# A change to a kernel

A Trainium2 kernel in Tile. Each change is traced through the code before it is run; then its result is given, and at the end why.

## The inputs

From the reference program:

~~~python
D_MODEL = 1024
BATCH = 1
SEQ = 1024
DEPTH = 1
CTX_LEN = 256
GRID_W = 64
CHUNK = 128
ROWS_PER_CHUNK = CHUNK // GRID_W
MIX_W = D_MODEL
S5_W = D_MODEL // 4
GM_W = MIX_W - S5_W
GM_HEAD_DIM = 128
GM_HEADS = GM_W // GM_HEAD_DIM
S5_GROUP = 16
S5_GROUPS = S5_W // S5_GROUP
S5_STATE = 64
IN_COLS = S5_W + 2 * GM_W
N_EXPERTS = 16
CAPACITY_FACTOR = 2
D_FF = 2816
ALPHA = (2.0 * DEPTH) ** 0.25
BETA = (8.0 * DEPTH) ** -0.25
LN_EPS = 1e-6
kernel_name = 'hybrid_gmlp_s5_ecmoe_prefix_dit_block'
_first_inputs = setup_inputs
_narrow_inputs = setup_inputs
~~~

The reference program's inputs, by name, type and shape:

~~~text
x: float32 [1, 1024, 1024]
c: float32 [1, 1024]
ctx: float32 [1, 256, 1024]
c_ctx: float32 [1024]
w_ada: float32 [1, 1024, 6144]
b_ada: float32 [1, 6144]
w_in: float32 [1, 1024, 1792]
gm_ws: float32 [1, 6, 128, 128]
gm_bs: float32 [1, 6, 128]
s5_a_re: float32 [1, 2, 16, 64]
s5_a_im: float32 [1, 2, 16, 64]
s5_log_step: float32 [1, 2, 16]
s5_b_re: float32 [1, 2, 16, 64, 16]
s5_b_im: float32 [1, 2, 16, 64, 16]
s5_c_re: float32 [1, 2, 16, 16, 64]
s5_c_im: float32 [1, 2, 16, 16, 64]
s5_d: float32 [1, 16, 16]
s5_w_glu: float32 [1, 256, 256]
s5_b_glu: float32 [1, 256]
w_out: float32 [1, 1024, 1024]
ln1_g: float32 [1, 1024]
ln1_b: float32 [1, 1024]
w_router: float32 [1, 1024, 16]
moe_w_gate: float32 [1, 16, 1024, 2816]
moe_w_up: float32 [1, 16, 1024, 2816]
moe_w_down: float32 [1, 16, 2816, 1024]
ln2_g: float32 [1, 1024]
ln2_b: float32 [1, 1024]
~~~

## The kernel

This version passes the check below. Parts that the changes do not touch are left out, as marked.

~~~python
import collections
import itertools
import math
from contextlib import ExitStack
import concourse.bass as bass
import concourse.tile as tile
from concourse import mybir
from concourse._compat import with_exitstack
F32 = mybir.dt.float32
F32R = mybir.dt.float32r
BF = mybir.dt.bfloat16
I32 = mybir.dt.int32
AF = mybir.ActivationFunctionType
OP = mybir.AluOpType
PSUM = bass.MemoryType.PSUM
D = 1024
SEQ = 1024
NT = SEQ // 128
E = 16
DFF = 2816
ALPHA = 2.0 ** 0.25
LN_EPS = 1e-6
MAGIC = 12582912.0
PI = math.pi
PPE = 33
PULL0 = 9
PULL1 = 1
PULL2 = 4.5
AHEAD = 3
NH = 4
NR = 1
FREE = 0, 4, 0, 2, 0, 0, 1, 1
FREE2 = 1
LASTMM = (0, 0), (0, 1), (1, 0), (1, 1), (2, 0), (3, 0), (2, 1), (3, 1)
STEPS = 3
WAIT = 20
LATE = 494, 509, 513, 517, 521, 523
FINAL = 508, 510, 512, 514, 516, 518, 520, 522, 525, 526
SPREAD = 28
WHOLE = 0, 2, 4, 6, 10, 12, 16, 18, 514, 517, 520, 523, 525, 526, 527
SMALL = [("ident", 128), ("combo", 130), ("before", 128), ("cc", 16), ("b_ada", 48), ("gm_bs", 6), ("b_glu", 2),
         ("w_router", 128), ("dcol", 8), ("id2", 16), ("tidx", 8), ("pidx", 1), ("slots", 128)]
LAG = 1, 2, 3, 4
HOLD = 0
EARLY = 2
HDVE = (1,)
MDVE = ()
START = "a0 a1 a2 a3 a4 a5 x0 a6 a7 w0 x1 x2 p w1".split()
PULLA = 2
CARRY = 0.0
HSACT = 1, 1, 1, 1, 1, 1, 1, 1
HMACT = 1, 1, 1, 1, 1, 1, 1, 1
ADAT = 0, 4
WO3 = 0
WODVE = 0, 1, 2, 3
UDRAIN = 4
GPOOL = 1
PULLS = 2
W8 = 6
W9 = 8
N1 = 0
XB = 3
def bc(ap, shape):
    return ap.to_broadcast(shape)
class S5:
    def __init__(self, nc, pool, psum, psum_tr, ident, id2, dcol):
        self.nc, self.ps, self.ptr = nc, psum, psum_tr
        self.ident, self.id2, self.dcol = ident, id2, dcol
        self.half = [pool, pool]
    def more(self, pool):
        self.half[1] = pool
    def t(self, name, *shape, tag=None, q=0):
        return self.half[q % 2].tile([128, *shape], F32, name=name, tag=tag or name)
    def exp(self, out, x, w):
        nc, v = self.nc, self.nc.vector
        xc, n, r, p = w[:, 0], w[:, 1], w[:, 2], w[:, 3]
        v.tensor_scalar(xc, x, -88.0, 88.3, op0=OP.max, op1=OP.min)
        v.tensor_scalar(n, xc, 1.4426950408889634, MAGIC, op0=OP.mult, op1=OP.add)
        v.tensor_scalar(n, n, -MAGIC, None, op0=OP.add)
        v.scalar_tensor_tensor(r, n, -0.693359375, xc, op0=OP.mult, op1=OP.add)
        v.scalar_tensor_tensor(r, n, 2.12194440e-4, r, op0=OP.mult, op1=OP.add)
        v.tensor_scalar(p, r, 1.0 / 5040, None, op0=OP.mult)
# ... lines 83 to 87 left out
    def cmul(self, o, a, b, t, v):
        v.tensor_tensor(t[0], a[0], b[0], OP.mult)
        v.tensor_tensor(t[1], a[1], b[1], OP.mult)
        v.tensor_tensor(t[2], a[0], b[1], OP.mult)
        v.tensor_tensor(t[3], a[1], b[0], OP.mult)
        v.tensor_tensor(o[0], t[0], t[1], OP.subtract)
        v.tensor_tensor(o[1], t[2], t[3], OP.add)
    def powers(self, out, base, n, t, sq, v):
# ... lines 96 to 100 left out
        while k < n:
            nxt = (sq[0][:, :, i:i + 1], sq[1][:, :, i:i + 1])
            self.cmul(nxt, cur, cur, [x[:, :, 0:1] for x in t], v)
            m = min(k, n - k)
            self.cmul([o[:, :, k:k + m] for o in out], [o[:, :, 0:m] for o in out],
                      [bc(x, [128, 16, m]) for x in nxt], [x[:, :, 0:m] for x in t], v)
            cur, k, i = nxt, k + m, i + 1
            yield
        return cur
    def flip(self, out, src, n, order, v):
        for c in range(2):
            o = out[c].rearrange("p (q d r) k -> p q d r k", q=4, d=2)
            s = src[c].rearrange("p (q d r) k -> p q d r k", q=4, d=2)
            for d in range(2):
                x = s[:, :, d, :, 0:n]
                v.tensor_copy(o[:, :, d], x if order[d] > 0 else x[:, :, :, ::-1])
    def load(self, src):
        self.par = self.t("par", 4, 160, tag="z0").rearrange("p a b -> p (a b)")
        self.nc.sync.dma_start(self.par[:, 0:560], src[:, 0:560])
    def load_c(self, src):
        self.pc = self.t("pc", 2, 256).rearrange("p a b -> p (a b)")
        self.nc.sync.dma_start(self.pc, src[:, 560:1072])
# ... lines 123 to 127 left out
        def parts(o, n, b):
            return [scr[:, o + 16 * b * i:o + 16 * b * (i + 1)].rearrange("p (a b) -> p a b", b=b) for i in range(n)]
# ... lines 130 to 228 left out
    def tmps(self, *shape):
        n = math.prod(shape)
        x = [self.t(f"tmp{i}", 320)[:, 0:n] for i in range(2)]
        if len(shape) == 3:
            return [y.rearrange("p (a b c) -> p a b c", a=shape[0], b=shape[1]) for y in x]
        return [y.rearrange("p (a b) -> p a b", a=shape[0]) for y in x]
# ... lines 235 to 248 left out
    def lift_b(self, q):
        c = slice(4 * q, 4 * q + 4)
        sh = [128, 4, 8, 16]
        self.bl = [self.t(f"bl{i}", 4, 8, 16, tag=f"bp{i}", q=q) for i in range(2)]
        yield from self.cmul2(self.bl, [bc(x[:, c, :, None], sh) for x in self.pb],
                              [bc(x[:, c, None, :], sh) for x in self.bb])
        for i in range(2):
            for gp in range(2):
                rows = slice(64 * gp, 64 * gp + 64)
                self.nc.vector.tensor_scalar(self.bz[i][rows, :, 16 * gp:16 * gp + 16], self.bb[i][rows, c],
                                             -1.0 if i else 1.0, None, op0=OP.mult)
    def turn_b(self):
        blT = [self.t(f"blT{i}", 4, 128) for i in range(2)]
        for i in range(2):
            ps = self.ptr()
            for k in range(4):
                self.nc.tensor.transpose(ps[:, k * 128:(k + 1) * 128], self.bl[i][:, k].rearrange("p j h -> p (j h)"),
                                         self.ident)
            self.nc.scalar.activation(blT[i].rearrange("p c x -> p (c x)"), ps, AF.Copy)
        return blT
    def lift_c(self, q):
        c = slice(4 * q, 4 * q + 4)
        sh = [128, 4, 9, 16]
        cri = [self.pc[:, 256 * i:256 * i + 256].rearrange("p (c h) -> p c h", h=16) for i in range(2)]
        self.cx = [self.t(f"cx{i}", 4, 9, 16, q=q) for i in range(2)]
        yield from self.cmul2(self.cx, [bc(x[:, c, :, None], sh) for x in self.pa],
                              [bc(x[:, c, None, :], sh) for x in cri])
    def phasors(self, q):
        c = slice(4 * q, 4 * q + 4)
        sh = [128, 4, 10, 16]
        e = [self.t(f"e{i}", 4, 160, q=q) for i in range(2)]
        yield from self.cmul2([x.rearrange("p c (a b) -> p c a b", a=10) for x in e],
                   [bc(x[:, c, :, None], sh) for x in self.ea], [bc(x[:, c, None, :], sh) for x in self.eb])
        return e
# ... lines 283 to 361 left out
    def read(self, q, u, mm, P, T, cx):
        nc = self.nc
        out = [mm(), mm()]
        for r in range(2):
# ... lines 366 to 369 left out
            for d in range(2):
                cc = d * 2 + r
                for i in range(2):
                    for gp in range(2):
                        rows = slice(gp * 64, gp * 64 + 64)
                        nc.tensor.matmul(o[gp], P[i][rows, cc, :],
                                         cx[i][rows, cc, 1 - d:9 - d, :].rearrange("p b h -> p (b h)"),
                                         start=False, stop=(d == 1 and i == 1))
        return [ps[:, 0:256].rearrange("p (r i h) -> p r i h", r=2, i=8) for ps in out]
@with_exitstack
def block_kernel(ctx: ExitStack, tc: tile.TileContext, a: dict, out: bass.AP):
    nc = tc.nc
    v, act, pe, pool = nc.vector, nc.scalar, nc.tensor, nc.gpsimd
    dram = ctx.enter_context(tc.tile_pool(name="dram", bufs=1, space=bass.MemoryType.DRAM))
    K = ctx.enter_context(tc.tile_pool(name="consts", bufs=1))
    S_ = ctx.enter_context(tc.tile_pool(name="slots", bufs=1))
    ctx.enter_context(tc.manual_schedule())
    pp = tc.tile_pool(name="psum", bufs=1, space=PSUM)
    banks = {"pool": pp.__enter__(), "mm": 2, "sp": 2, "tr": 2, "ac": 1, "rk": 1}
    def bank(name):
        return banks["pool"].tile([128, 512], F32, name=name, bufs=banks[name])
    def mm():
        return bank("mm")
    def trp():
        return bank("tr")
    def acp():
        return bank("ac")
    turn = itertools.cycle(("ac", "rk"))
    def acp2():
        return bank(next(turn))
    x_d = a["x"].rearrange("(t p) d -> t p d", p=128)
    mix_d = dram.tile([NT, 128, 768], F32, name="mix_d")
    n2_d = dram.tile([SEQ, D], F32, name="n2_d")
    tz_d = dram.tile([4, 32, 512], F32, name="tz_d")
    g_d = dram.tile([2, D], F32, name="g_d")
    acc_d = dram.tile([SEQ, D], F32, name="acc_d")
    src = [a["w_ada"][i] for i in range(8)] + [a["w_in"][i] for i in range(3)]
    ada_at, w_at = {}, {0: 9, 1: 10}
    pair = 0
    for h in range(1, 6):
        for i in range(2):
            if h < 4:
                ada_at[pair] = len(src)
                src += [a["w_ada"][8 + 2 * pair], a["w_ada"][9 + 2 * pair]]
                pair += 1
            if h < 5 and i == 0:
                w_at[h + 1] = len(src)
                src.append(a["w_in"][h + 2])
    wo_at = len(src)
    src += [a["w_out"][i] for i in (1, 2, 3, 0)]
    n_pre = len(src)
    seq = []
    for e in range(E):
        for n in range(6):
            g = 2 if n < 5 else 1
            b = e * PPE + n * 6
            seq += [(e, n, "g", j, b + j) for j in range(g)]
            seq += [(e, n, "u", j, b + g + j) for j in range(g)]
            if n:
                seq += [(e, n - 1, "d", j, b - 2 + j) for j in range(2)]
        seq += [(e, 5, "d", 0, e * PPE + 32)]
    queue = [("w", i) for i in range(len(seq))]
    for i, item in zip(LATE, [("l2", 0), *(("acc", i) for i in range(NT // 2)), ("last", 0)]):
        queue.insert(queue.index(("w", i)), item)
    queue = [("gate", i) for i in range(4)] + queue
    load_item = {"w": lambda t, i, eng: eng.dma_start(t, a["w_moe"][seq[i][4]]),
                 "gate": lambda t, i, eng: eng.dma_start(t, a["w_ada"][20 + i])}
    raw = {}
    state = {"next": 0}
    turns = dict.fromkeys(("big", "raw", "wh", "wl"), 0)
    free = collections.deque((S_, f"s{i}") for i in (8, 9, 10, 12))
    held = {}
    def slot(name, kind, shape, dtype=F32):
        first, n = {"big": (0, 8), "raw": (8, 2), "wh": (10, 2), "wl": (12, 2)}[kind]
        i = first + turns[kind] % n
        turns[kind] += 1
        return S_.tile(shape, dtype, name=name, tag=f"s{i}")
    def load_pre(i):
        raw[i] = slot("raw", "big" if i < 8 else "raw", [128, 2048])
        nc.sync.dma_start(raw[i], src[i])
    def load_next(eng=nc.sync):
        i = state["next"]
        if i < n_pre:
            load_pre(i)
        elif i < n_pre + len(queue):
            item = queue[i - n_pre]
            held[item] = pl, tag = free.popleft()
            raw[item] = pl.tile([128, 2048], F32, name="raw", tag=tag)
            load_item[item[0]](raw[item], item[1], eng)
        state["next"] = i + 1
    def load_to(n, eng=nc.sync):
        while state["next"] < n_pre + n:
            load_next(eng)
    sp = K.tile([128, a["small"].shape[1]], F32, name="sp")
    nc.sync.dma_start(sp, a["small"])
    off = {}
    o = 0
    for name, w in SMALL:
        off[name] = sp[:, o:o + w]
        o += w
    ident, combo, before = off["ident"], off["combo"], off["before"]
    bcol = off["b_ada"].rearrange("p (c o) -> p c o", o=1)
    w_r = off["w_router"].rearrange("p (k e) -> p k e", e=E)
    mhalf = K.tile([128, 8], F32, name="mhalf")
    v.memset(mhalf, -0.5)
    def stats(x, st, mv, rstd, w=512):
        for i in range(x.shape[1] // w):
            v.bn_stats(st[:, i], x[:, i * w:(i + 1) * w])
        end_stats(st, mv, rstd)
    def end_stats(st, mv, rstd):
        v.bn_aggr(mv, st)
        pool.tensor_scalar(rstd, mv[:, 1:2], LN_EPS, None, op0=OP.add)
        pool.tensor_tensor(rstd, rstd, mhalf[:, 0:1], OP.pow)
    def open_pool(name, side=None):
        c = tc.tile_pool(name=name, bufs=1, side=side) if side else tc.tile_pool(name=name, bufs=1)
        return c, c.__enter__()
    def close(c):
        c.__exit__(None, None, None)
    def finish_stats(st):
        mv = K.tile([128, 2], F32, name="mv", bufs=3)
        rstd = K.tile([128, 1], F32, name="rstd", bufs=3)
        end_stats(st, mv, rstd)
        return mv, rstd
    def row_stats(x):
        st = K.tile([128, 2, 6], F32, name="st", bufs=3)
        for i in range(2):
            v.bn_stats(st[:, i], x[:, i * 512:(i + 1) * 512])
        return finish_stats(st)
# ... lines 498 to 506 left out
    NI = len(items)
    tok, turned, xm = {}, {}, {}
    def tok_load(i):
        if i >= NI:
            return
        kind, t = items[i]
        xt = X_.tile([128, D], F32, name="xt", bufs=XB)
        nc.sync.dma_start(xt, x_d[t] if kind == "x" else a["ctx"][t * 128:(t + 1) * 128])
        tok[i] = [xt, None]
    def tok_stats(i):
        if i < NI:
            tok[i][1] = row_stats(tok[i][0])
    def tok_norm(i):
        if i < NI:
            xt, (mv, rstd) = tok[i]
            v.tensor_scalar(xt, xt, mv[:, 0:1], rstd, op0=OP.subtract, op1=OP.mult)
    def tok_turn(i):
        if i >= NI:
            return
        xt = tok.pop(i)[0]
        turned[i] = []
        for half in range(2):
            p = trp()
            for c in range(4):
                k = 4 * half + c
                pe.transpose(p[:, c * 128:(c + 1) * 128], xt[:, k * 128:(k + 1) * 128], ident)
            turned[i].append(p)
    def take(i):
        kind, t = items[i]
        s = slice(t % 2 * 128, t % 2 * 128 + 128)
        return [x[:, :, s] for x in xm[kind, t // 2]]
    def tok_mod(i, parts=(0, 1)):
        if i >= NI:
            return
        kind, t = items[i]
        if t % 2 == 0 and 0 in parts:
            xm[kind, t // 2] = [slot(n, "big", [128, 8, 256], F32R) for n in ("xmH", "xmL")]
        mod = mod1[:, :, 0 if kind == "x" else 1]
        hi, lo = take(i)
        for half in parts:
            p = turned[i][half]
            t = X_.tile([128, 4, 128], F32, name="xmt", bufs=2)
# ... lines 549 to 558 left out
    def ada_piece(i, p):
        t = raw.pop(i).rearrange("p (k n) -> p k n", k=8)
        for r in range(2):
            for c in range(4):
                k = 2 * c + r
                pe.matmul(p[32 * c:32 * c + 32], s_t[:, k, :], t[:, k, :], start=(r == 0), stop=(r == 1),
                          tile_position=(0, 32 * c))
    def ada_pair(i, j, pl, tag, bufs):
        p = mm()
        ada_piece(i, p[:, 0:256])
        ada_piece(j, p[:, 256:512])
        rows = pl.tile([128, 512], F32, name="arow", tag=tag, bufs=bufs)
        act.activation(rows, p, AF.Copy)
        return rows
    def conv_w(i, first=8):
        h = slot("wh", "wh", [128, 8, 256], F32R)
        l = slot("wl", "wl", [128, 8, 256], F32R)
        t = raw[i].rearrange("p (k n) -> p k n", k=8)
        act.activation(h, t, AF.Copy)
        for eng, s in ((v, slice(0, first)), (pool, slice(first, 8))):
            if s.start < s.stop:
                eng.tensor_tensor(l[:, s], t[:, s], h[:, s].bitcast(F32), OP.subtract)
        return h, l
    def proj(p, xh, xl, w):
        for k in range(8):
            pe.matmul(p, xh[:, k], w[0][:, k], start=(k == 0), stop=False)
            pe.matmul(p, xh[:, k], w[1][:, k], start=False, stop=False)
            pe.matmul(p, xl[:, k], w[0][:, k], start=False, stop=(k == 7))
    zk = Z_.tile([128, 8, 256], F32, name="zk")
    def z_s5(i):
        kind, t = items[i]
        if kind == "c":
            t += 6
        p = mm()
        proj(p[:, 0:256], *take(i), ws5)
        z = X_.tile([128, 256], F32, name="zs5", bufs=2)
        act.activation(z, p[:, 0:256], AF.Copy)
        pool.dma_start(zk[t * 16:(t + 1) * 16], z)
    def by_group(q, t, s):
        act.activation(t[s], zk.rearrange("p j (g h) -> p g j h", h=16)[s, 4 * q:4 * q + 4, ::-1], AF.Copy)
        return t.rearrange("p g j h -> p g (j h)")
    ctx_done, lat_done = [], []
    ready, driven, built, read = [], [], [], []
    def lifted(q):
        yield from s5.lift_b(q)
        yield from s5.lift_c(q)
        while len(driven) < q:
            yield "pause"
        blT = s5.turn_b()
        e = yield from s5.phasors(q)
        ready.append((e, blT))
        yield from s5.toeplitz(q, act.dma_start, tz_d)
        built.append((s5.T, s5.cx))
    def lift_flow():
# ... lines 613 to 615 left out
        U = A_.tile([128, 16, 160], F32, name="U")
        u.append(U)
        c = slice(96, 128)
        for q2 in range(2):
            zts = [by_group(2 * q2 + q, A_.tile([128, 4, 8, 16], F32, name="zt", tag=f"bp{q}"), c) for q in range(2)]
# ... lines 621 to 628 left out
        for q in range(1, 4):
            while len(read) < q - 1:
                yield "pause"
            yield from lifted(q)
    u = []
    def s5_flow():
        while not lat_done or not u:
            yield "pause"
        U = u[0]
        for q2 in range(2):
            zts = [by_group(2 * q2 + q, H_.tile([128, 4, 8, 16], F32, name="zt", bufs=2), slice(0, 128))
# ... lines 640 to 647 left out
        yk = Z_.tile([128, 8, 256], F32, name="yk", tag="zk")
        yield "pause"
        for q in range(4):
            while len(ready) <= q:
                yield "pause"
            e, blT = ready[q]
# ... lines 654 to 656 left out
            P = s5.P
            yield "pause"
            while len(built) <= q:
                yield "pause"
            r = s5.read(q, U, acp2, P, *built[q])
# ... lines 662 to 667 left out
        G_ = later["G"]
        gT = G_.tile([128, 2, SEQ], F32, name="gT")
        wglu = G_.tile([128, 2, 256], F32, name="wglu")
# ... lines 671 to 689 left out
        for ch, s, p in halves:
            sg = G_.tile([128, 512], F32, name="sg", bufs=4)
# ... lines 692 to 694 left out
        for (ch, s, p), sg in zip(halves, sgs):
            (pool if s.start and GPOOL else v).tensor_tensor(sg, sg, gT[:, ch, s], OP.mult)
        yield "pause"
        for (ch, s, p), sg in zip(halves, sgs):
            act.activation(sH[0][:, ch, s], sg, AF.Copy)
        yield "pause"
        for (ch, s, p), sg in zip(halves, sgs):
            (pool if s.start and GPOOL else v).tensor_tensor(sL[0][:, ch, s], sg, sH[0][:, ch, s].bitcast(F32),
                                                             OP.subtract)
    sH, sL, heads_last, later = [], [], [], {}
    flows = [lift_flow(), s5_flow()]
    left = [0.0]
    def pull(n):
        left[0] = min(left[0], CARRY) + n
        for f in flows[::-1]:
            while left[0] > 0:
                y = next(f, "pause")
                if y == "pause":
                    break
                left[0] -= y or 1.0
# ... lines 715 to 723 left out
    s_t = K.tile([128, 8, 32], F32, name="s_t")
    v.memset(s_t, 0.0)
    act.activation(s_t[:, :, 0:2], off["cc"].rearrange("p (k c) -> p k c", c=2), AF.Silu)
    mod1 = K.tile([128, 16, 2], F32, name="mod1")
    mod2 = K.tile([128, 16], F32, name="mod2")
# ... lines 729 to 733 left out
    ws = W_.tile([128, 6, 128], F32, name="ws")
    def ada_cols(i, rows):
        for c in range(2):
            k = 2 * i + c
            pe.matmul(cols1[:, 2 * k:2 * k + 2], rows[:, c * 128:(c + 1) * 128], combo[:, 0:2], start=True, stop=True)
    rows = []
    for i in range(8):
        p = mm()
        ada_piece(i, p[:, 0:256])
        rows.append(X_.tile([128, 256], F32, name="arow", tag="xmt", bufs=2))
# ... lines 744 to 763 left out
    live, stored = {}, []
    def head_a(h, t):
        p = mm()
        proj(p[:, 0:256], *take(t + 2), wc)
        uv = W_.tile([128, 256], F32, name="uv", bufs=LAG[3] + 2)
        st = W_.tile([128, 8], F32, name="hst", bufs=4)
        if HSACT[t]:
            act.activation(uv[:, 128:256], p[:, 128:256], AF.Gelu_apprx_tanh, accum_out=st[:, 0:1])
            act.activation(uv[:, 0:128], p[:, 0:128], AF.Gelu_apprx_tanh)
            pool.tensor_scalar(st[:, 1:2], st[:, 0:1], -1.0 / 128, None, op0=OP.mult)
        else:
            act.activation(uv, p[:, 0:256], AF.Gelu_apprx_tanh)
        live[h, t] = [uv, st]
    def head_s(h, t):
        uv, st = live[h, t]
        x = uv[:, 128:256]
        if HSACT[t]:
            act.activation(W_.tile([128, 128], BF, name="hjunk"), x, AF.Square, bias=st[:, 1:2], scale=1.0,
# ... lines 782 to 787 left out
        mv = W_.tile([128, 2], F32, name="hmv", bufs=3)
# ... lines 789 to 792 left out
    def head_n(h, t):
        uv, st = live[h, t]
        act.activation(uv[:, 128:256], uv[:, 128:256], AF.Identity, scale=st[:, 3:4], bias=st[:, 4:5])
    def head_p(h, t):
        p = bank("sp")
        pe.matmul(p[:, 0:128], ws[:, h, :], live[h, t][0][:, 128:256], start=True, stop=True)
        live[h, t].append(p)
    def head_m(h, t):
        uv, _, p = live.pop((h, t))
        u, x = uv[:, 0:128], uv[:, 128:256]
        if HMACT[t]:
            act.activation(x, p[:, 0:128], AF.Identity, bias=off["gm_bs"][:, h:h + 1], scale=1.0)
            pool.tensor_tensor(u, u, x, OP.mult)
        else:
            v.scalar_tensor_tensor(u, p[:, 0:128], off["gm_bs"][:, h:h + 1], u, op0=OP.add, op1=OP.mult)
        stored.append((mix_d[t, :, h * 128:(h + 1) * 128], u))
    units = [(h, t) for h in range(6) for t in range(NT)]
    NU = len(units)
    def unit(i):
        if i < NU:
            head_a(*units[i])
        for f, lag in zip((head_s, head_n, head_p), LAG):
            if 0 <= i - lag < NU:
                f(*units[i - lag])
        if stored:
            act.dma_start(*stored.pop(0))
        if 0 <= i - LAG[3] < NU:
            head_m(*units[i - LAG[3]])
    arows = {}
    def ada_a(n):
        arows[n] = ada_pair(ada_at[n], ada_at[n] + 1, H_, "arow", 1)
        load_next()
        load_next()
# ... lines 826 to 843 left out
    def conv_wo(i):
        t = raw[wo_at + i].rearrange("p (k n) -> p k n", k=2)
        wo_slots.append([(S_, f"s{(turns['big'] + n) % 8}") for n in range(2)])
        h, l = [slot(n, "big", [128, 2, D], F32R) for n in ("woH", "woL")]
        if i in WODVE:
            v.tensor_copy(h, t)
        else:
            act.activation(h, t, AF.Copy)
        v.tensor_tensor(l, t, h.bitcast(F32), OP.subtract)
        k = 2 * ((i + 1) % 4)
        wo[k] = h[:, 0], l[:, 0]
        wo[k + 1] = h[:, 1], l[:, 1]
    loaded = {}
    def b_load(t):
        ml = B_.tile([128, 768], F32, name="ml", bufs=2)
        nc.sync.dma_start(ml, mix_d[t])
        xt = B_.tile([128, D], F32, name="xr", bufs=3)
        nc.sync.dma_start(xt, x_d[t])
        loaded[t] = ml, xt
    mixT = {}
    def b_tr(t):
        ml = loaded[t][0]
        mh = B_.tile([128, 6, 128], F32R, name="mh", bufs=2)
        mL = B_.tile([128, 6, 128], F32R, name="mL", bufs=2)
        for c0, n in ((0, 4), (4, 2)):
            p = trp()
            for c in range(n):
                pe.transpose(p[:, c * 128:(c + 1) * 128], ml[:, (c0 + c) * 128:(c0 + c + 1) * 128], ident)
            x = p[:, 0:n * 128].rearrange("p (c k) -> p c k", c=n)
            act.activation(mh[:, c0:c0 + n], x, AF.Copy)
            v.tensor_tensor(mL[:, c0:c0 + n], x, mh[:, c0:c0 + n].bitcast(F32), OP.subtract)
        mixT[t] = mh, mL
    def b_mm(t, half, between=None):
# ... lines 877 to 880 left out
        for i, k in enumerate((2, 3, 4, 5, 6, 7, 0, 1)):
            xh, xl = (sH[0][:, k, s], sL[0][:, k, s]) if k < 2 else (mh[:, k - 2], mL[:, k - 2])
            wh, wl = wo[k]
            if between and i <= LAG[3] + 1:
                between(i)
            pe.matmul(p, xh, wh[:, n], start=(i == 0), stop=False)
# ... lines 887 to 932 left out
    for i in range(NT, NU):
# ... lines 934 to 936 left out
        unit(i)
        if h < 4 and t in ADAT:
            ada_a(n_ada)
            n_ada += 1
        if n_ada - 1 in arows and t - 1 in ADAT:
            ada_b(n_ada - 1)
        if t == 2 and h + 1 < 6:
            wn = conv_w(w_at[h + 1])
            load_next()
# ... lines 946 to 950 left out
        if len(read) == 4 and not later:
# ... lines 952 to 955 left out
            g1row = B_.tile([128, D], F32, name="g1row")
            nc.sync.dma_start(g1row, bc(g_d[0:1], [128, D]))
        if h == 5 and t > LAG[3]:
            b_load(t - LAG[3] - 1)
    def last_units(k):
        unit(NU + k)
        if NT + k - LAG[3] - 1 < 3:
            b_load(NT + k - LAG[3] - 1)
# ... lines 964 to 973 left out
    R_ = ctx.enter_context(tc.tile_pool(name="route", bufs=1))
    pb2, B2_ = open_pool("phaseB2")
    aff = K.tile([128, NT, E], F32, name="aff")
    rank = K.tile([128, NT, E], F32, name="rank")
    aux = K.tile([128, NT, E, 5], BF, name="aux")
    ones1 = K.tile([128, 1], BF, name="ones1")
    v.memset(ones1, 1.0)
    w_rm = B2_.tile([128, 8, E], F32, name="w_rm")
# ... lines 982 to 985 left out
    shift_r = B2_.tile([1, E], F32, name="shift_r")
    v.tensor_copy(shift_r, p[0:1, 0:E])
    ones32 = B2_.tile([1, 128], F32, name="ones32")
# ... lines 989 to 993 left out
    def b_res(t, half, p):
        if half == 0:
            live_r[t] = [B_.tile([128, D], F32, name="r", bufs=2), None]
            st = K.tile([128, 2, 6], F32, name="st", bufs=3)
# ... lines 998 to 1006 left out
    def b_ln(t, store=True):
        r, (mv, rstd) = live_r[t]
        v.scalar_tensor_tensor(r, r, mv[:, 0:1], l1g, op0=OP.subtract, op1=OP.mult)
        v.scalar_tensor_tensor(r, r, rstd, l1b, op0=OP.mult, op1=OP.add)
        act.activation(accst[:, t % 2], r, AF.Copy, scale=ALPHA)
        if store:
            b_store(t)
        live_r[t][1] = row_stats(r)
    def b_store(t):
        act.dma_start(acc_d[t * 128:(t + 1) * 128], accst[:, t % 2])
    def b_norm(t):
        r, (mv, rstd) = live_r.pop(t)
        n2 = B2_.tile([128, D], F32, name="n2", bufs=2)
        v.tensor_scalar(n2, r, mv[:, 0:1], rstd, op0=OP.subtract, op1=OP.mult)
        nc.sync.dma_start(n2_d[t * 128:(t + 1) * 128], n2)
        live_n[t] = n2
    def mod_experts(out, p, k, dve):
        if dve:
            v.tensor_scalar(out, p, mod2[:, 8 + k:9 + k], mod2[:, k:k + 1], op0=OP.mult, op1=OP.add)
        else:
            act.activation(out, p, AF.Identity, scale=mod2[:, 8 + k:9 + k], bias=mod2[:, k:k + 1])
    def b_route_a(t, dve=HDVE):
        n2 = live_n.pop(t)
        hT = [B2_.tile([128, 512], F32, name=f"hT{i}", bufs=2) for i in range(2)]
# ... lines 1031 to 1040 left out
    def b_route_b(t):
        hT = live_h.pop(t)
        p = acp()
        for k in range(8):
            pe.matmul(p[:, 0:E], hT[k // 4][:, 128 * (k % 4):128 * (k % 4) + 128], w_rm[:, k], start=(k == 0),
                      stop=False)
        pe.matmul(p[:, 0:E], ones32, shift_r, start=False, stop=True)
        live_p[t] = p
    def b_soft(t):
        p = live_p.pop(t)
        sm = B2_.tile([128, 4], F32, name="sm", bufs=2)
        res = B2_.tile([128, E], F32, name="res", bufs=2)
        x = aff[:, t]
        v.tensor_reduce(sm[:, 0:1], p[:, 0:E], axis=mybir.AxisListType.X, op=OP.max)
        v.tensor_scalar(x, p[:, 0:E], sm[:, 0:1], None, op0=OP.subtract)
        act.activation(x, x, AF.Exp)
        v.tensor_reduce(sm[:, 1:2], x, axis=mybir.AxisListType.X, op=OP.add)
        v.reciprocal(sm[:, 2:3], sm[:, 1:2])
        v.tensor_scalar(x, x, sm[:, 2:3], None, op0=OP.mult)
        live_aff[t] = res
    def split_gate(t):
        res, x = live_aff.pop(t), aff[:, t]
        v.tensor_copy(aux[:, t, :, 2], x)
        v.tensor_tensor(res, x, aux[:, t, :, 2], OP.subtract)
        v.tensor_copy(aux[:, t, :, 3], res)
        v.tensor_tensor(res, res, aux[:, t, :, 3], OP.subtract)
        v.tensor_copy(aux[:, t, :, 4], res)
    row = B2_.tile([128, NT, 128], F32, name="affrow")
    ranks = []
    def rank_t(t):
        p = trp()
        pe.transpose(p[:, 0:128], aff[:, t, 0:1].to_broadcast([128, 128]), ident)
        act.activation(row[:, t], p[:, 0:128], AF.Copy)
    def rank_a(t):
        gt = B2_.tile([128, 2 * NT, 128], BF, name="gt")
        if t:
            v.tensor_tensor(gt[:, NT + 1:NT + 1 + t], bc(row[:, t:t + 1], [128, t, 128]),
                            bc(aff[:, 0:t, 0:1], [128, t, 128]), OP.is_le)
        s = aff[:, t, 0:1]
        v.tensor_scalar(gt[:, 0:t + 1], row[:, 0:t + 1], s, None, op0=OP.is_lt)
        v.scalar_tensor_tensor(gt[:, NT], row[:, t], s, before, op0=OP.is_equal, op1=OP.mult)
        live_gt[t] = gt
    def rank_b(t):
        if t == 0:
            ranks.append(bank("rk"))
        p, gt = ranks[0], live_gt.pop(t)
        for c in range(t + 1):
            pe.matmul(p[:, c:c + 1], gt[:, c], ones1, start=(t == 0), stop=False)
        for c in range(t):
            pe.matmul(p[:, t:t + 1], gt[:, NT + 1 + c], ones1, start=False, stop=False)
        pe.matmul(p[:, t:t + 1], gt[:, NT], ones1, start=False, stop=(t == NT - 1))
    accst = Z_.tile([128, 2, D], F32, name="accst", tag="zk")
    l1g = B2_.tile([128, D], F32, name="l1g")
    l1b = B2_.tile([128, D], F32, name="l1b")
# ... lines 1095 to 1124 left out
    def gate2(i, pl, tag, bufs):
        items = [("gate", 2 * i + j) for j in range(2)]
        arows[6 + i] = ada_pair(*items, pl, tag, bufs)
        free.extend(held[j] for j in items)
# ... lines 1129 to 1171 left out
    C_ = ctx.enter_context(tc.tile_pool(name="phaseC", bufs=1))
    pp = tc.tile_pool(name="psumC", bufs=1, space=PSUM)
# ... lines 1174 to 1176 left out
    slots = off["slots"]
    def rank_rest():
        scr = C_.tile([128, 1024], F32, name="scr", tag="place")
# ... lines 1180 to 1183 left out
        over, same = [bf[:, i:i + 128].rearrange("p (t e) -> p t e", e=E) for i in (256, 384)]
# ... lines 1185 to 1190 left out
        def count(m, n):
            p = bank("rk")
            q = p[:, 0:n * E].rearrange("p (c e) -> p c e", e=E)
            for t in range(NT):
                pe.matmul(q, onesb, m[:, t], start=(t == 0), stop=(t == NT - 1))
            return q
        def ahead(m):
            p = bank("rk")
            q = p[:, 0:NT * E].rearrange("p (t e) -> p t e", e=E)
            pe.matmul(q, beforeb, m, start=True, stop=False)
            for t in range(NT - 1):
                pe.matmul(q[:, t + 1:], onesb, bc(m[:, t:t + 1], [128, NT - 1 - t, E]), start=False,
                          stop=(t == NT - 2))
            return q
# ... lines 1205 to 1230 left out
        c = count(over[:, :, None], 1)
        v.tensor_scalar(cand[:, 0:1], c, -1.0, 128.0, op0=OP.mult, op1=OP.add)
        c = ahead(same)
        m = enough[:, :, 0]
        v.tensor_tensor(m, c, bc(cand[:, 0:1], [128, NT, E]), OP.is_lt)
        v.tensor_tensor(m, m, same, OP.mult)
        v.tensor_tensor(over, m, over, OP.add)
        yield
        c = ahead(over)
        v.scalar_tensor_tensor(key, over, -1024.0, c, op0=OP.mult, op1=OP.add)
        v.tensor_scalar(rank[:, :, 1:E], key[:, :, 1:E], 1024.0, None, op0=OP.add)
    route = {}
    def route_flow(e):
        oh = R_.tile([128, NT, 128], BF, name="oh", bufs=1)
        if e:
            v.tensor_tensor(oh, bc(slots[:, None, :], [128, NT, 128]), bc(rank[:, :, e:e + 1], [128, NT, 128]),
                            OP.is_equal)
        else:
            for c in range(NT):
                v.tensor_scalar(oh[:, c], slots, rank[:, c, 0:1], None, op0=OP.is_equal)
        yield
        p = trp()
        for c in range(NT):
            pe.matmul(p[:, 0:5], oh[:, c], aux[:, c, e, :], start=(c == 0), stop=(c == NT - 1))
        ax = R_.tile([128, 8], F32, name="ax", bufs=3)
        idx = R_.tile([128, 1], I32, name="idx", bufs=3)
        v.tensor_copy(ax[:, 1:5], p[:, 1:5])
        v.scalar_tensor_tensor(idx, p[:, 0:1], 128.0, ax[:, 1:2], op0=OP.mult, op1=OP.add)
        v.tensor_tensor(ax[:, 5:6], ax[:, 2:3], ax[:, 3:4], OP.add)
        v.tensor_tensor(ax[:, 6:7], ax[:, 5:6], ax[:, 4:5], OP.add)
        xg = C_.tile([128, D], F32, name="xg", tag="yt")
        pool.indirect_dma_start(out=xg, out_offset=None, in_=n2_d,
                                in_offset=bass.IndirectOffsetOnAxis(ap=idx[:, :1], axis=0))
        for i in range(WAIT if e > 1 else 5):
            yield "gather" if i == 0 else None
        XH = C_.tile([128, 8, 128], F32R, name="XH", bufs=2)
        XL = C_.tile([128, 8, 128], F32R, name="XL", bufs=2)
        ts = []
        for half in range(2):
            p = trp()
            for c in range(4):
                k = 4 * half + c
                pe.transpose(p[:, c * 128:(c + 1) * 128], xg[:, k * 128:(k + 1) * 128], ident)
            t = C_.tile([128, 4, 128], F32, name="xgt", tag="arow", bufs=2)
            for c in range(4):
                mod_experts(t[:, c], p[:, c * 128:(c + 1) * 128], 4 * half + c, e == 0 and half)
            ts.append(t)
            yield
        for half in range(2):
            s = slice(4 * half, 4 * half + 4)
            act.activation(XH[:, s], ts[half], AF.Copy)
            v.tensor_tensor(XL[:, s], ts[half], XH[:, s].bitcast(F32), OP.subtract)
        route[e] = XH, XL, ax, idx, ts
    def load_acc(t, i, eng):
        assert len(added) == E - 1
        nc.sync.dma_start(t.rearrange("p (u d) -> p u d", u=2),
                          acc_d[256 * i:256 * i + 256].rearrange("(u p) d -> p u d", u=2))
    def load_last(t, i, eng):
        assert len(added) == E - 1
        pool.indirect_dma_start(out=t[:, 0:D], out_offset=None, in_=acc_d,
                                in_offset=bass.IndirectOffsetOnAxis(ap=route[E - 1][3][:, :1], axis=0))
    added = []
    load_item |= {"acc": load_acc, "last": load_last, "l2": lambda t, i, eng: None}
    l2rows = []
    def spread_l2():
        l2 = raw["l2", 0]
        for i in range(2):
            for m in halves:
                p = mm()
                r = slice(32 * i, 32 * i + 1)
                pe.matmul(p, combo[r, 2:130], l2rows[0][r, m], start=True, stop=True)
                act.activation(l2[:, D * i:][:, m], p, AF.Copy)
    out_f = out.rearrange("o t d -> (o t) d")
    def last_flow():
        l2g, l2b = raw["l2", 0][:, 0:D], raw["l2", 0][:, D:]
        work, sts, stores = [], [], []
        for k in range(NT + 2):
            if k < NT:
                work.append(raw["acc", k // 2][:, D * (k % 2):][:, 0:D])
                st = C_.tile([128, 5], F32, name="fst", bufs=4)
                sts.append(st)
                act.activation(R_.tile([128, D], BF, name="junk", tag="oh"), work[k], AF.Copy, accum_out=st[:, 0:1])
                pool.tensor_scalar(st[:, 1:2], st[:, 0:1], 1.0 / D, None, op0=OP.mult)
                pool.tensor_scalar(st[:, 4:5], st[:, 0:1], -1.0 / D, None, op0=OP.mult)
            if 0 < k <= NT:
                st = sts[k - 1]
                act.activation(R_.tile([128, D], BF, name="junk", tag="oh"), work[k - 1], AF.Square, bias=st[:, 4:5],
                               scale=1.0, accum_out=st[:, 2:3])
                pool.tensor_scalar(st[:, 3:4], st[:, 2:3], 1.0 / D, LN_EPS, op0=OP.mult, op1=OP.add)
                pool.tensor_tensor(st[:, 3:4], st[:, 3:4], mhalf[:, 0:1], OP.pow)
            if k > 1:
                x, st = work[k - 2], sts[k - 2]
                v.scalar_tensor_tensor(x, x, st[:, 1:2], l2g, op0=OP.subtract, op1=OP.mult)
                v.scalar_tensor_tensor(x, x, st[:, 3:4], l2b, op0=OP.mult, op1=OP.add)
                stores.append((128 * (k - 2), x))
            if state["next"] >= n_pre + len(queue):
                while stores:
                    r, x = stores.pop(0)
                    nc.sync.dma_start(out_f[r:r + 128], x)
            yield
    def last_rows():
        l2g, l2b = raw["l2", 0][:, 0:D], raw["l2", 0][:, D:]
        yt = C_.tile([128, D], F32, name="yt")
        st = K.tile([128, 2, 6], F32, name="st", bufs=3)
# ... lines 1335 to 1340 left out
        v.scalar_tensor_tensor(yt, yt, rstd, l2b, op0=OP.mult, op1=OP.add)
# ... lines 1342 to 1345 left out
    def conv_next():
        if cpos[0] >= len(seq):
            return
        i = cpos[0]
        cpos[0] += 1
        x = raw.pop(("w", i))
        if i in WHOLE:
            conv[i] = x, None
            return
        h = C_.tile([128, 2048], F32R, name="eh", bufs=NH)
        pl, tag = spare[0]
        l = pl.tile([128, 2048], F32R, name="el", tag=tag)
        spare[0], held["w", i] = held["w", i], spare[0]
        act.activation(h, x, AF.Copy)
        v.tensor_tensor(l, x, h.bitcast(F32), OP.subtract)
        conv[i] = h, l
    at = {q[:4]: i for i, q in enumerate(seq)}
    def hidden_t(n):
        hs = cur.pop(("hid", n))
        nk = 4 if n < 5 else 2
        p = trp()
        for c in range(nk):
            pe.transpose(p[:, c * 128:(c + 1) * 128], hs[:, c * 128:(c + 1) * 128], ident)
        if at[e, n, "d", 0] in WHOLE:
            t = C_.tile([128, 512], F32, name="t", tag="tH", bufs=2)
            act.activation(t[:, 0:nk * 128], p[:, 0:nk * 128], AF.Copy)
            cur["t", n] = t, None
            return
        tH = C_.tile([128, 512], F32R, name="tH", bufs=2)
        tL = C_.tile([128, 512], F32R, name="tL", bufs=2)
        act.activation(tH[:, 0:nk * 128], p[:, 0:nk * 128], AF.Copy)
        v.tensor_tensor(tL[:, 0:nk * 128], p[:, 0:nk * 128], tH[:, 0:nk * 128].bitcast(F32), OP.subtract)
        cur["t", n] = tH, tL
    ranking = rank_rest()
    tail = last_flow()
    for y in route_flow(0):
        if y == "gather":
            gate2(1, C_, "hs", 2)
            for k in range(max(EARLY, STEPS)):
                if k < STEPS:
                    next(ranking)
                if k < EARLY:
                    conv_next()
            while free:
                load_next(pool)
    for _ in range(AHEAD - EARLY):
        conv_next()
    nxt = None
    cur = {}
    n_scat = 0
    for i, (e, n, kind, j, _) in enumerate(seq):
        XH, XL, ax, idx, XW = route[e]
        if n == 0 and kind == "g" and j == 0:
            nxt = itertools.chain(iter([None] * HOLD) if e == 0 else (), ranking if e == 0 else (), route_flow(e + 1) if e + 1 < E else ())
            cur["y"] = [acp(), acp()]
        h, l = conv.pop(i)
        if kind == "g" and j == 1 and n > 0:
            hidden_t(n - 1)
        if kind == "d" and n > 2 and j == 1:
            hidden_t(n + 1)
        if kind in "gu":
            if j == 0:
                cur[kind] = mm()
            w = 512 if n < 5 else 256
            kk = 2048 // w
            hh = h.rearrange("p (k n) -> p k n", k=kk)
            p = cur[kind][:, 0:w]
            if l is not None:
                ll = l.rearrange("p (k n) -> p k n", k=kk)
            for c in range(kk):
                k = kk * j + c
                if l is None:
                    pe.matmul(p, XW[k // 4][:, k % 4], hh[:, c], start=(k == 0), stop=(k == 7))
                    continue
                pe.matmul(p, XH[:, k], hh[:, c], start=(k == 0), stop=False)
                pe.matmul(p, XH[:, k], ll[:, c], start=False, stop=False)
                pe.matmul(p, XL[:, k], hh[:, c], start=False, stop=(k == 7))
            if k == 7 and kind == "g":
                hs = C_.tile([128, 512], F32, name="hs", bufs=2)
                act.activation(hs[:, 0:w], p, AF.Silu)
                cur["hs"] = hs
            elif k == 7:
                hs = cur["hs"]
                v.tensor_tensor(hs[:, 0:w], p, hs[:, 0:w], OP.mult)
                cur["hid", n] = hs
        else:
            tH, tL = cur["t", n]
            hh = h.rearrange("p (k n) -> p k n", k=2)
            if l is not None:
                ll = l.rearrange("p (k n) -> p k n", k=2)
            for half, c in itertools.product(range(2), range(2)):
                k = 2 * j + c
                first = n == 0 and k == 0
                last = n == 5 and k == 1
                sl = slice(k * 128, (k + 1) * 128)
                y = cur["y"][half]
                m = halves[half]
                if l is None:
                    pe.matmul(y, tH[:, sl], hh[:, c, m], start=first, stop=last)
                    continue
                pe.matmul(y, tH[:, sl], hh[:, c, m], start=first, stop=False)
                pe.matmul(y, tH[:, sl], ll[:, c, m], start=False, stop=False)
                pe.matmul(y, tL[:, sl], hh[:, c, m], start=False, stop=last)
            if n == 5:
                if e == E - 1:
                    last_rows()
                    break
                yt = C_.tile([128, D], F32, name="yt", bufs=1)
                for half in range(2):
                    m = slice(512 * half, 512 * half + 512)
                    v.scalar_tensor_tensor(yt[:, m], cur["y"][half], ax[:, 6:7], g2row[:, m], op0=OP.mult,
                                           op1=OP.mult)
                pool.indirect_dma_start(out=acc_d, out_offset=bass.IndirectOffsetOnAxis(ap=idx[:, :1], axis=0),
                                        in_=yt, in_offset=None, compute_op=OP.add)
                added.append(e)
        free.append(held["w", i])
        load_next()
        if i == 0:
            ada_b(7)
        if i == 8:
            g2row = C_.tile([128, D], F32, name="g2row")
            nc.sync.dma_start(g2row, bc(g_d[1:2], [128, D]))
        if i == len(seq) - 60:
            l2rows.append(C_.tile([128, D], F32, name="l2rows", tag="place"))
            for r in range(2):
                nc.sync.dma_start(l2rows[0][32 * r:32 * r + 1], a["lnrows"][2 + r:3 + r])
        if i == len(seq) - SPREAD:
            spread_l2()
        for _ in range(FINAL.count(i)):
            next(tail)
        next(nxt, None)
        conv_next()
        if n == 5 and kind == "d":
            for _ in nxt:
                pass
    pp.__exit__(None, None, None)
def kernel(**inputs):
    import numpy as _np
    import concourse.bacc as _bacc
    import concourse.tile as _tile
    from concourse import mybir as _mybir
    from concourse.bass_utils import run_bass_kernel_spmd as _run
    g = {k: _np.asarray(x) for k, x in inputs.items()}
    f32 = _np.float32
    con = _np.ascontiguousarray
    def kp(w):
        return w.reshape(-1, 128, w.shape[1]).transpose(1, 0, 2)
    def split(w, n):
        p, k, m = w.shape
        return w.reshape(p, k, m // n, n).transpose(2, 0, 1, 3).reshape(m // n, p, k * n)
    arr = {}
    arr["x"] = g["x"][0]
    arr["ctx"] = g["ctx"][0]
    arr["w_ada"] = split(kp(g["w_ada"][0]), 256)
    arr["b_ada"] = g["b_ada"]
    w_in = kp(g["w_in"][0])
    u, vv = w_in[:, :, 256:1024], w_in[:, :, 1024:1792]
    chunks = [w_in[:, :, 0:256]]
    for h in range(6):
        s = slice(128 * h, 128 * h + 128)
        chunks.append(_np.concatenate([u[:, :, s], vv[:, :, s]], axis=2))
    arr["w_in"] = _np.stack([c.reshape(128, 2048) for c in chunks])
    arr["gm_ws"] = g["gm_ws"][0].transpose(2, 0, 1)
    arr["w_glu"] = kp(g["s5_w_glu"][0])
    arr["w_out"] = kp(g["w_out"][0]).reshape(128, 4, 2, D).transpose(1, 0, 2, 3).reshape(4, 128, 2048)
    arr["lnrows"] = _np.concatenate([g["ln1_g"], g["ln1_b"], g["ln2_g"], g["ln2_b"]], axis=0)
    def cols(m):
        m = m.reshape(2, 4, 2, 2, 64, *m.shape[3:])
        m = _np.moveaxis(m, (3, 4, 1, 0, 2), (0, 1, 2, 3, 4))
        return m.reshape(128, -1)
    ls = _np.broadcast_to(g["s5_log_step"][0][:, :, None], (2, 16, 64))
    arr["s5par"] = _np.concatenate(
        [cols(g["s5_a_re"][0]), cols(g["s5_a_im"][0]), cols(ls), cols(g["s5_b_re"][0]), cols(g["s5_b_im"][0]),
         cols(g["s5_c_re"][0].transpose(0, 1, 3, 2)), cols(g["s5_c_im"][0].transpose(0, 1, 3, 2))], axis=1)
    combo = _np.zeros((128, 130), f32)
    for r in range(4):
        combo[32 * r, 0] = 1.0
        combo[32 * r + 1, 1] = 1.0
        combo[32 * r, 2:] = 1.0
# ... lines 1525 to 1527 left out
    id2[0:32] = _np.tile(_np.eye(16, dtype=f32), (2, 1))
# ... lines 1529 to 1563 left out
    for name, x in arr.items():
        x = con(x)
        arrays[f"in_{name}"] = x
        args[name] = nc.dram_tensor(f"in_{name}", x.shape, _mybir.dt.from_np(x.dtype), kind="ExternalInput").ap()
    o = nc.dram_tensor("out_0", (1, SEQ, D), _mybir.dt.float32, kind="ExternalOutput").ap()
# ... lines 1569 to 1573 left out
~~~

## The check

Each version is built for the chip and then run in the instruction-level simulator with its race detector on. The run must end, and the outputs must be finite and agree with the reference within bounds. A version can fail by a data race, a semaphore race, a deadlock, NaN or inf, wrong values, a read of memory that it has not written, or a refusal by the build. The simulator fills memory that was never written with NaN and refuses most reads of bytes that still belong to an earlier tile. Tile gives a tile its slot at its first write; tiles of one tag take their slots in the order in which the code first writes them, while other ready work may be reordered; a deadlock over slots is found when the kernel is built.

## Change 1, to the kernel above

~~~diff
--- before.py
+++ after.py
@@ -33,7 +33,7 @@
 FREE2 = 1
 LASTMM = (0, 0), (0, 1), (1, 0), (1, 1), (2, 0), (3, 0), (2, 1), (3, 1)
 STEPS = 3
-WAIT = 20
+WAIT = 12
 LATE = 494, 509, 513, 517, 521, 523
 FINAL = 508, 510, 512, 514, 516, 518, 520, 522, 525, 526
 SPREAD = 28
@@ -428,6 +428,9 @@
             if n:
                 seq += [(e, n - 1, "d", j, b - 2 + j) for j in range(2)]
         seq += [(e, 5, "d", 0, e * PPE + 32)]
+    for i in range(len(seq) - 3, 0, -1):
+        if seq[i][1:4] == (5, "d", 0):
+            seq[i:i + 3] = seq[i + 1], seq[i + 2], seq[i]
     queue = [("w", i) for i in range(len(seq))]
     for i, item in zip(LATE, [("l2", 0), *(("acc", i) for i in range(NT // 2)), ("last", 0)]):
         queue.insert(queue.index(("w", i)), item)
@@ -1274,11 +1277,14 @@
             t = C_.tile([128, 4, 128], F32, name="xgt", tag="arow", bufs=2)
             for c in range(4):
                 mod_experts(t[:, c], p[:, c * 128:(c + 1) * 128], 4 * half + c, e == 0 and half)
+                if c < 3:
+                    yield
             ts.append(t)
             yield
         for half in range(2):
             s = slice(4 * half, 4 * half + 4)
             act.activation(XH[:, s], ts[half], AF.Copy)
+            yield
             v.tensor_tensor(XL[:, s], ts[half], XH[:, s].bitcast(F32), OP.subtract)
         route[e] = XH, XL, ax, idx, ts
     def load_acc(t, i, eng):
@@ -1396,7 +1402,8 @@
     for i, (e, n, kind, j, _) in enumerate(seq):
         XH, XL, ax, idx, XW = route[e]
         if n == 0 and kind == "g" and j == 0:
-            nxt = itertools.chain(iter([None] * HOLD) if e == 0 else (), ranking if e == 0 else (), route_flow(e + 1) if e + 1 < E else ())
+            nxt = itertools.chain(iter([None] * (HOLD if e == 0 else 4)), ranking if e == 0 else (), route_flow(e + 1) if e + 1 < E else ())
+        if n == 0 and kind == "d" and j == 0:
             cur["y"] = [acp(), acp()]
         h, l = conv.pop(i)
         if kind == "g" and j == 1 and n > 0:
@@ -1475,7 +1482,7 @@
             next(tail)
         next(nxt, None)
         conv_next()
-        if n == 5 and kind == "d":
+        if n == 4 and kind == "d" and j == 1:
             for _ in nxt:
                 pass
     pp.__exit__(None, None, None)
~~~

### Trace

1. The hunks in order.
 - `WAIT` goes from 20 to 12: the number of yields between the gather of `xg` and its transposes, for e > 1.
 - A loop over `seq` moves each (e,5,"d",0) behind the next two items. This shifts indices into `queue`, `at`, `WHOLE`, `LATE`, `conv`, `held`.
 - Yields between the `mod_experts` calls: the PSUM tile `p` (tag "tr") and `t` (tag "arow", 2 buffers) live longer.
 - A yield between the XH cast and the XL subtract.
 - `nxt` gets four leading Nones for e > 0, and `cur["y"]` is taken at (e,0,"d",0).
 - The drain of `nxt` moves from the n=5 down item to (4,"d",1).

2. The reorder by hand. Each expert has 33 items, with (e,5,d,0) at 33e+32. The loop runs i downward from 525. The last expert's item sits at 527 and is not met. For e=14, i=494: positions 494, 495, 496 become (15,0,g,0), (15,0,g,1), (14,5,d,0). The moved item lands above i, so it is not met again. For e=0: 32, 33, 34 become g0(1), g1(1), d5(0). The pattern needs two g items after it, and n=0 has g=2. The swap precedes `queue` and `at`, and loads use `seq[i][4]`, the chunk number carried in the tuple. Each weight therefore still reaches its own item.

3. Does `WHOLE` now name other items? Only 33k-1, 33k and 33k+1 changed, for k=1..15. The set holds 0..18 and 514..527, none of them in 32..34 or 494..496. `hidden_t` tests `at[e, n, "d", 0] in WHOLE` with rebuilt indices, so the plain and split forms still agree.

4. Is `route[e]` present at each read? g0(1) at 32 reads `route[1]`. The drain runs at (0,4,d,1), position 31, after `next(nxt, None)`, and finishes `route_flow(1)`. That exists in time. d5(0) at 34 unpacks `route[0]`, still in the dict. `ax` and `idx` have bufs=3; d5(e) needs index e, while e+1 exists and e+2 is not yet written (step 6). For e=15 the chain holds only four Nones.

5. Hidden state across the interleave. `hidden_t(5)` is called at d(4,1), where the loop's `e` is still the old expert. It stores `cur["t", 5]`, read at d5 two items later. The next `tH`/`tL` comes from `hidden_t(0)` at g1 of n=1, offset 5, after d5 at offset 1. The new "hs" tile at g1(e+1) has two buffers, and the old one was already read by the transposes at d(4,1). `cur["g"]` of e+1 opens at g0 and closes at g1, in an "mm" bank that the "ac" accumulators do not use.

6. Does `xg` collide with `yt`? Both use tag "yt" in `C_`, one slot. For e ≥ 1, with offsets relative to 33e: `nxt` is set at -1. The Nones are consumed at -1, 0, 1, 2; `oh` is built at 3 and the gather issued at 4. `yt` of the previous expert is written at offset 1 and its scatter is issued there. The order is xg(e) written and transposed, yt(e-1) written and scattered, xg(e+1) gathered. The slot release waits for the scatter to read, and nothing earlier depends on the new gather. For e=0 there is no previous `yt`. With no Nones the gather would have come at offset 0, ahead of `yt`; the line `HOLD if e == 0 else 4` prevents that.

7. The accumulators. `y` for e+1 is now taken at (e+1,0,d,0), offset 8, after d5(e) at offset 1 has read `cur["y"]`. Without that move d5 would have used the wrong tiles. Expert 0 takes its pair at item 8, before `y = cur["y"][half]`. `start=first` is on that first down item and `stop` on d5, so each bank holds one accumulation group. The bank counts of the second PSUM pool are left out, but the number taken is unchanged.

8. Can the longer-lived `p` block the "tr" slots? If a `hidden_t` call between c=0 and c=3 had only p's bank to take, its ACT copy would sit ahead of the ACT read that frees it: a cycle. `hidden_t` runs at offsets 5, 11, 17, 23, 27, 31, at least four apart. A half spans steps s to s+3, and `hidden_t` runs at the head of an item while the step runs at the tail, so only s+1..s+3 count: at most one call. For e ≥ 1: the gather's yield is at 4, the eleven others at 5..15, half 0 at 16..19, half 1 at 20..23, casts at 24..26. The calls at 17 and 23 fall one in each half. With the two "tr" banks of the first pool this closes; the second pool's dict is partly left out. For expert 0 the remaining `ranking` steps are unseen, but the gap of four holds for any s, and the drain runs the steps contiguously.

9. Is `ts(0)` overwritten before its last plain read at item 18 or earlier? Tag "arow" has two buffers. In `route_flow(1)` the wait is `5`, not `WAIT`, and `HOLD` is 0, so the first `t` falls on the same step as before. The second comes three steps later, not earlier. ts(15) has no successor.

10. XH and XL have two buffers. The pair for e+1 is first written in items of e, after every use of the pair for e-1. The cast precedes the subtract in code even with a yield between, and `route[e]` is set after both.

11. The Python check `assert len(added) == E - 1`. Expert 14 now appends at 496, not 494. ("acc", 0) has queue index 4 + 509 + 1 = 514. One load is issued per item, so it is issued at item 514 - Q, Q being the entries already loaded. Q is four gates plus the weight slots in rotation. The s-tags give 14 slots, so Q = 18 and the load comes at 496. In item 496 `added.append` precedes `load_next()`. The lines filling `free` are partly left out. The load then waits on the scatter through the tracked `acc_d`.

12. The `FINAL`, `SPREAD` and -60 indices lie at 468, 500 and 508..526, where items did not move. `g2row` is loaded at 8 and first used at 34.

13. Weighing. No certain fault was found. The riskiest new access is `yt` at d5(e) sharing one slot with the next gather, closed by the four leading Nones. The late `added` entry is next, closed with no item to spare. The forecast is a pass, with residual risk in the unseen fill of `free` and the second PSUM pool's counts.

Verdict before the run: it passes the check (chance of passing: 85 in 100).

### Result

The version passed the check. It also gave the right result on a Trainium2 chip.

## Why change 1 passed

A near version deadlocked:

~~~text
DeadlockException: Deadlock detected!
Tile yt_6658 (needed by I-6659, InstTensorScalarPtr from kernel.py::1463) is waiting for a slot of tag 'yt' (without tag= or offset=, a tile's tag is its name) of pool 'phaseC' (bufs=1); all of that tag's slots are held by xg_6638.
If the tiles on a line above must be live at the same time, raise bufs= for their tag or give some of them another tag.
  line 1576, in kernel: with _tile.TileContext(nc) as tc:
~~~

From that version to this one:

~~~diff
--- before.py
+++ after.py
@@ -1403,5 +1403,5 @@
         XH, XL, ax, idx, XW = route[e]
         if n == 0 and kind == "g" and j == 0:
-            nxt = itertools.chain(iter([None] * HOLD) if e == 0 else (), ranking if e == 0 else (), route_flow(e + 1) if e + 1 < E else ())
+            nxt = itertools.chain(iter([None] * (HOLD if e == 0 else 4)), ranking if e == 0 else (), route_flow(e + 1) if e + 1 < E else ())
         if n == 0 and kind == "d" and j == 0:
             cur["y"] = [acp(), acp()]
~~~

`xg` carries `tag="yt"`, so the gathered rows and the scaled output `yt` share the one slot of that tag in `C_`. After the reorder, the last down item of expert e-1 runs at offset 1, behind `g0` (-1) and `g1` (0) of expert e, and `yt` is written there. The gather for e+1 must be coded after it.

`iter([None] * (HOLD if e == 0 else 4))` ensures this for e > 0. Four empty steps fall at -1, 0, 1 and 2, `oh` at 3, the gather at 4. Expert 0 has no earlier `yt`.

The near version lacks only that line. `oh` came at -1 and the gather at 0, so `xg` held the slot when `yt` was needed, as `yt_6658` and `xg_6638` show. The release needs the transposes of both halves of `xg`, twelve and sixteen steps later. Likely ring, since the message prints only one edge: those PE transposes follow matmuls needing `v.tensor_tensor(l, x, ...)` splits coded on VectorE after `yt`, which waits for the slot.

The rule comes from the message: tiles of one tag with `bufs=1` cannot both be live. The original kernel was protected because the last down item preceded the next `g0`, where `nxt` is created. Both check and chip runs passed.

The trace in hindsight. The forecast was right. Step 6 decided it: it counted the gather at offset 4 against `yt` at 1, and named offset 0 without the Nones, which the near run bears out. A slip in step 5: "read at d5 two items later"; for expert 0, d(4,1) is at 31 and d5 at 34, three items later. These counts hold: 528 items, queue index 514, the two halves at 16..19 and 20..23, `hidden_t` at 5, 11, 17, 23, 27, 31. Step 11 rested on unprinted fills of `free`; the pass shows that the assertion on `added` held, not that Q is 18. Steps 7 and 8 rested on unprinted bank counts of the second PSUM pool, and step 8 on the remaining `ranking` steps; the pass settles that nothing deadlocked there.

To carry over. When a reorder moves an expert's last write past the start of the next expert, list the tiles that share a `bufs=1` tag and count, step by step, whether the next tile's first write still comes after the older one's.
